# A change to a kernel

A Trainium2 kernel in raw Bass. Each change is traced through the code before it is run; then its result is given, and at the end why.

## The inputs

From the reference program:

~~~python
D_MODEL = 1024
BATCH = 1
SEQ = 128
DEPTH = 2
DEC_BATCH = 1
DEC_SEQ = 512
PAST_LEN = 128
GRID_W = 64
ROPE_BASE = 10000.0
EPS = 1e-6
Q_BLOCK = 128
H_M = 4
DK_M = 64
DV_M = 128
MLSTM_CHUNK = 64
F_BIAS = 3.0
H_A = 8
Q_RANK = 384
KV_RANK = 256
NOPE_A = 64
ROPE_A = 32
V_A = 64
H_D = 4
DK_D = 64
DV_D = 128
D_FF = 4 * D_MODEL
IN_SPLITS = (H_M * DK_M, H_M * DK_M, H_M * DV_M, H_M * DV_M, 4 * H_M,
             Q_RANK, KV_RANK, ROPE_A,
             H_D * 2 * DK_D, H_D * 2 * DK_D, H_D * DV_D,
             3 * D_MODEL)
IN_COLS = (2 * H_M * DK_M + 2 * H_M * DV_M + 4 * H_M + Q_RANK + KV_RANK + ROPE_A
           + 4 * H_D * DK_D + H_D * DV_D + 3 * D_MODEL)
kernel_name = "hybrid_mlstm_mla_diffattn_dit_step"
~~~

The reference program's inputs, by name, type and shape:

~~~text
x_prompt: float32 [1, 128, 1024]
x_sample: float32 [1, 512, 1024]
c: float32 [1, 1024]
cache_mla_ckv: float32 [1, 2, 128, 256]
cache_mla_krope: float32 [1, 2, 128, 32]
cache_diff_k: float32 [1, 2, 128, 4, 128]
cache_diff_v: float32 [1, 2, 128, 4, 128]
state_mlstm_C: float32 [1, 2, 2, 4, 64, 128]
state_mlstm_n: float32 [1, 2, 2, 4, 64]
state_mlstm_m: float32 [1, 2, 2, 4]
c_ctx: float32 [1024]
w_mod: float32 [2, 1024, 6144]
b_mod: float32 [2, 6144]
norm1_g: float32 [2, 1024]
w_in: float32 [2, 1024, 6832]
mlstm_gate_b: float32 [2, 16]
mlstm_norm_g: float32 [2, 512]
mla_q_norm_g: float32 [2, 384]
mla_w_q_up: float32 [2, 384, 768]
mla_kv_norm_g: float32 [2, 256]
mla_w_kv_up: float32 [2, 256, 1024]
diff_lambda: float32 [2, 4, 64]
diff_norm_g: float32 [2, 512]
w_br_mlstm: float32 [2, 512, 1024]
w_br_mla: float32 [2, 512, 1024]
w_br_diff: float32 [2, 512, 1024]
w_out: float32 [2, 1024, 1024]
norm2_g: float32 [2, 1024]
w_ff1: float32 [2, 1024, 4096]
w_ff2: float32 [2, 4096, 1024]
final_norm_g: float32 [1024]
~~~

## The kernel

This version passes the check below. Parts that the changes do not touch are left out, as marked.

~~~python
import math
from contextlib import ExitStack
import numpy as np
import concourse.bass as bass
from concourse import mybir
D = 1024
CTX, LAT, PAST = 128, 512, 128
DEPTH = 2
T = CTX + LAT
TK = T + PAST
HALF = T // 2
P = 128
KD = D // P
H_M, DK_M, DV_M = 4, 64, 128
H_A, NOPE, ROPE, V_A = 8, 64, 32, 64
Q_RANK, KV_RANK = 384, 256
KQ, KKV = Q_RANK // P, KV_RANK // P
H_D, DK_D, DV_D = 4, 64, 128
D_FF = 4 * D
EPS = 1e-6
GRID_W = 64
ROPE_BASE = 10000.0
# ... lines 23 to 29 stand in the diff
FIRST_BLOCK, DENSE = {}, 0
for _name, _n in STAGES:
    FIRST_BLOCK[_name] = DENSE
    DENSE += _n
BLOCKS = MOD_BLOCKS + DENSE
# ... lines 35 to 43 stand in the diff
              ("ma", H_A * 5), ("merge_a", 16),
              ("dv", 2), ("dq", 4), ("dk", 4), ("da", H_D * 10), ("merge_d", 16),
              ("wout", 8), ("norm2", 1), ("ff", 64)]
FIRST_USE, USES = {}, 0
for _name, _n in USE_STAGES:
    FIRST_USE[_name] = USES
    USES += _n
# ... lines 51 to 53 left out
for _name, _n in SPLIT_STAGES:
# ... lines 55 to 57 left out
FIRST_SQ, SQUARES = {}, 0
for _name, _n in SQ_STAGES:
    FIRST_SQ[_name] = SQUARES
    SQUARES += _n
FIRST_SQ_USED, SQ_USED = {}, 0
for _name, _n in SQ_STAGES:
# ... lines 64 to 69 left out
    at, out = 0, {}
# ... lines 71 to 73 left out
    return out, at
SMALL, SMALL_W = _columns([("bmod", 48), ("n1", 8), ("n2", 8), ("ng_m", 4), ("ng_q", KQ), ("ng_kv", KKV),
                           ("ng_d", 4), ("gb", 2), ("m0row", 1), ("m0", UNITS), ("lam", 256), ("lam_init", 2),
# ... lines 77 to 83 stand in the diff
    d, h = divmod(u, H_M)
    return d, h, 64 * (h % 2), h // 2, 32 * d + h
def trunk(nc, xT, condT, consts, small_d, past_d, w_d, yT, o_ckv, o_kr, o_dk, o_dv, o_C, o_n, o_m):
# ... lines 87 to 89 left out
    with ctx:
        base = [(nc.sbuf_base + 63) // 64 * 64]
        def at(name, shape, offset, dt=f32):
            return nc.alloc_sbuf_tensor_at(name, shape, dt, offset=offset)
        def sb(name, shape, dt=f32):
            off = base[0]
            base[0] += (int(np.prod(shape[1:])) * 4 + 63) // 64 * 64
            return at(name, shape, off, dt)
        def sem(name):
            return ctx.enter_context(nc.semaphore(name))
        x = sb("x", [P, KD, T])
        act_hi, act_lo = sb("act_hi", [P, KD, T], f32r), sb("act_lo", [P, KD, T], f32r)
        raw = sb("raw", [P, RAW, BLK])
        w_hi, w_lo = sb("w_hi", [P, SPLIT, BLK], f32r), sb("w_lo", [P, SPLIT, BLK], f32r)
        y_at = base[0]
        y = sb("y", [P, KD, T])
# ... lines 106 to 115 stand in the diff
        stage = sb("stage", [P, 2, T])
        A0 = base[0]
        qm, km = at("qm", [P, 2, T], A0), at("km", [P, 2, T], A0 + 5120)
# ... lines 119 to 130 left out
        acq = at("acq", [P, KQ, T], A0 + 35840)
# ... lines 132 to 143 left out
        two = ctx.enter_context(nc.psum_tensor("two", [P, 2, 512], f32))
        last_two = ctx.enter_context(nc.psum_tensor("last_two", [P, 2, 512], f32))
        one = [last_two[:, b, :] for b in range(2)]
        def c_(name, rows_=slice(0, P)):
            return cst[rows_, CONST[name][0]:CONST[name][1]]
# ... lines 149 to 155 stand in the diff
        C0 = s_("C0").rearrange("p (a e) -> p a e", e=DV_M)
        g_half, g_diff, neg_lam = cols[:, 0:4], cols[:, 4:8], cols[:, 8:9]
        lam_tmp = cols[:, 9:12]
        neg_max, row_sum = cols[:, 12:16], cols[:, 16:20]
        raw_loaded = [sem(f"raw_loaded{i}") for i in range(RAW)]
        mod_block_used = sem("mod_block_used")
        split_ready, block_used = sem("split_ready"), sem("block_used")
        ready, free = [sem("ready_a"), sem("ready_b")], [sem("free_a"), sem("free_b")]
# ... lines 164 to 169 stand in the diff
        sq_ready, sq_used = sem("sq_ready"), sem("sq_used")
        rs_ready, rs_used = sem("rs_ready"), sem("rs_used")
        whole, hi_done, lo_done = sem("whole"), sem("hi_done"), sem("lo_done")
        src_ready = sem("src_ready")
        vm_ready, qk_ready, mo_ready = sem("vm_ready"), sem("qk_ready"), sem("mo_ready")
        gate_rows, soft_rows, rows_ready, expm_ready = sem("gate_rows"), sem("soft_rows"), sem("rows_ready"), sem("expm_ready")
        colsT_ready, colsT_copied = sem("colsT_ready"), sem("colsT_copied")
        bc_ready, bc_copied, w_inter_ready, qw_ready = sem("bc_ready"), sem("bc_copied"), sem("w_inter_ready"), sem("qw_ready")
        arg_ready, e_ready, a_ready, a_used = sem("arg_ready"), sem("e_ready"), sem("a_ready"), sem("a_used")
        num_ready, num_copied = sem("num_ready"), sem("num_copied")
        kw_ready, state_ready, state_copied = sem("kw_ready"), sem("state_ready"), sem("state_copied")
        rden_ready = sem("rden_ready")
        gate_ready, y_done = sem("gate_ready"), sem("y_done")
        past_loaded = sem("past_loaded")
        raw_kept, roped = sem("raw_kept"), sem("roped")
        kv_norm_done, k_rope_done, kn_copied = sem("kv_norm_done"), sem("k_rope_done"), sem("kn_copied")
        qnope_copied, v_copied = sem("qnope_copied"), sem("v_copied")
        maxed, exped, p_ready = sem("maxed"), sem("exped"), sem("p_ready")
        pT_ready, pT_copied, o_ready, o_copied = sem("pT_ready"), sem("pT_copied"), sem("o_ready"), sem("o_copied")
        relu_ready, relu_used = sem("relu_ready"), sem("relu_used")
        x_updated, y_final = sem("x_updated"), sem("y_final")
# ... lines 191 to 195 left out
        def wait_free(pe, l, i, more=0):
            pe.wait_ge(free[i % 2], l * (USES // 2) + more + i // 2 + 1)
        def wait_ready(e, l, i, more=0):
            e.wait_ge(ready[i % 2], l * (USES // 2) + more + i // 2 + 1)
# ... lines 200 to 206 left out
        LATE = 4
# ... lines 208 to 211 left out
        block = ctx.enter_context(nc.Block())
        @block.sync
        def _(sp):
# ... lines 215 to 237 stand in the diff
        @block.gpsimd
# ... lines 239 to 261 stand in the diff
            def block_start(l, b, more=0):
                pe.wait_ge(split_ready, l * DENSE + more + (b + 1 + RAW))
            def project(l, first_use, first_block, tiles, nk, hi, lo, n=HALF, arrived=None, more_b=0, more_u=0):
                for p in range(tiles * nk):
                    m, k = divmod(p, nk)
                    b, q = divmod(p, 8)
                    slot, col = (first_block + b) % SPLIT, P * q
                    if q == 0:
                        block_start(l, first_block + b, more_b)
                    t, _, _ = buf(first_use + m)
# ... lines 272 to 275 left out
                    for h in range(2):
# ... lines 277 to 280 left out
                        if q == 0 and h == 0:
                            first.then_inc(block_used, 1)
                        mm(ps, wh, al, start=False, stop=False)
                        last = mm(ps, wl, ah, start=False, stop=k == nk - 1)
                    if k == nk - 1:
                        last.then_inc(ready[(first_use + m) % 2], 1)
            def project_tokens(l, first_use, first_block, arrived=None):
# ... lines 288 to 290 left out
                for b in range(4):
                    block_start(l, first_block + b)
                    slot = (first_block + b) % SPLIT
                    if arrived is not None:
                        pe.wait_ge(lo_done, arrived(2 * b + 1))
                    for t in range(5):
                        for kk in range(2):
                            k = 2 * b + kk
                            wh, wl = w_hi[:, slot, 512 * kk:512 * kk + 512], w_lo[:, slot, 512 * kk:512 * kk + 512]
                            ah, al = act_hi[:, k, P * t:P * t + P], act_lo[:, k, P * t:P * t + P]
                            first = mm(outs[t], ah, wh, start=k == 0, stop=False)
                            if t == 0 and kk == 0:
                                first.then_inc(block_used, 1)
                            mm(outs[t], al, wh, start=False, stop=False)
                            last = mm(outs[t], ah, wl, start=False, stop=k == KD - 1)
                        if b == 3 and t in (1, 4):
                            last.then_inc(ready[t // 4], 1)
            def sums(l, use, first_sq, n, per_layer=SQUARES, off=0):
                wait_free(pe, l, use, off)
                for k in range(n):
                    sum_step(l, use, first_sq, n, k)
            def sum_step(l, use, first_sq, n, k):
                t, b, _ = buf(use)
                pe.wait_ge(sq_ready, l * SQUARES + first_sq + k + 1)
                for h in range(2):
                    last = mm(t[:, h, 0:HALF], ones, sq[:, k % 2, h * HALF:(h + 1) * HALF],
                              start=k == 0, stop=k == n - 1)
                last.then_inc(ready[b] if k == n - 1 else sq_used, 1)
            def head_sums(l, name, heads):
                for h in heads:
                    n = HEAD_NORMS[name] + h
                    pe.wait_ge(sq_ready, l * SQUARES + FIRST_SQ[name] + h + 1)
                    if h >= 2:
                        pe.wait_ge(head_sum_free, l * 8 + n - 1)
                    for a in range(2):
# ... lines 326 to 338 stand in the diff
                    for g in range(2):
                        if head_norm and p == 0:
                            head_sums(l, head_norm, (2 * g, 2 * g + 1))
                        project(l, u + g, b + g, 1, KD, act_hi, act_lo)
                    project(l, u + 2, b + 2, 2, 4, o_hi, o_lo,
                            arrived=(lambda k: l * SPLITS + FIRST_SPLIT[split_name] + k + 1) if p == 0 else None)
            def attend(l, name, maps, unit0, head0, q_of, k_of, v_of, heads, prob, probT):
                units = [(h, t) for h in range(heads) for t in range(5)]
                def scores(i):
# ... lines 348 to 350 left out
                    for m in range(maps):
                        use = FIRST_USE[name] + maps * i + m
                        wait_free(pe, l, use)
                        ps, b, _ = buf(use)
                        n = (k1 - k0) // (1 if t == LATE else 2)
                        for c in range((k1 - k0) // n):
                            last = mm(ps[:, c, 0:n], q_of(h, m)[:, q0:q1], k_of(h, m)[:, k0 + c * n:k0 + c * n + n],
                                      start=True, stop=True)
                        last.then_inc(ready[b], 1)
                def turn(i):
# ... lines 361 to 364 left out
                    src = prob[:, maps * (i % 2), :]
                    for c in range(1 if t == LATE else 5):
                        out = two[:, 0, P * c:P * c + P] if c < 4 else two[:, 1, 0:P]
                        last = nc.tensor.transpose(out, src[:, P * c:P * c + P], ident)
                    last.then_inc(pT_ready, 1)
                def values(i):
# ... lines 371 to 375 left out
                    if t == LATE:
                        last = mm(one[1][0:m, 0:CTX], v_of(h, 0), probT[:, i % 2, 0, :], start=True, stop=True)
                    else:
                        for c in range(5):
                            last = mm(one[0][0:m, P * t:P * t + P], v_of(h, c + 1), probT[:, i % 2, c, :],
                                      start=c == 0, stop=c == 4)
                    last.then_inc(o_ready, 1)
# ... lines 383 to 390 left out
            pe.wait_ge(cst_loaded, 32)
            pe.wait_ge(started, 1)
# ... lines 393 to 412 stand in the diff
                    mm(two[:, 1, ROWS * t:ROWS * t + ROWS], rows[0][:, P * t:P * t + P], ident[0:ROWS, 0:ROWS],
                       start=True, stop=True)
                for j in range(2):
                    last = mm(two[:, 0, P * j:P * j + P], km[:, j, 0:CTX], ident, start=True, stop=True)
                last.then_inc(colsT_ready, 1)
                def broadcast(u):
                    if u == 0:
# ... lines 420 to 426 stand in the diff
                def span(u, j):
                    if j == LATE:
                        return 0, CTX
                    return (CTX + P * j, T) if u < H_M else (CTX, CTX + P * (j + 1))
                def m_scores(i):
                    u, j = divmod(i, 5)
                    _, h, par, pair, _ = unit(u)
                    s0, _ = queries(j)
# ... lines 435 to 437 left out
                    t, b, _ = buf(use)
                    mm(t[:, 0, 0:q1 - q0], km[par:par + 64, pair, s0:s0 + P], qm[par:par + 64, pair, q0:q1],
                       start=True, stop=True).then_inc(ready[b], 1)
                def m_values(i):
                    u, j = divmod(i, 5)
                    d, h, par, pair, row = unit(u)
                    if j == 0:
                        pe.wait_ge(qw_ready, l * UNITS + u + 1)
                        if u:
                            pe.wait_ge(num_copied, l * UNITS + u)
# ... lines 448 to 458 left out
                    else:
                        mm(one[0][:, q0 - CTX:q1 - CTX], v, A, start=False, stop=j == 3)
                        mm(big[0][0:ROWS, 1, q0 - CTX:q1 - CTX], den_sel[:, u, :], A, start=False,
                           stop=u == UNITS - 1 and j == 3).then_inc(a_used, 1)
                broadcast(0)
                m_scores(0)
# ... lines 465 to 472 stand in the diff
                pe.wait_ge(mod_kept, l + 1)
                for u in range(UNITS):
                    _, h, _, _, _ = unit(u)
                    mm(two[0:DK_M, u // 4, P * (u % 4):P * (u % 4) + P], kw[:, u, :], vm[:, 0, P * h:P * h + P],
                       start=True, stop=True)
                    last = mm(one[1][0:DK_M, u:u + 1], kw[:, u, :], ones[:, 0:1], start=True, stop=True)
                last.then_inc(state_ready, 1)
# ... lines 480 to 482 left out
                for j in range(UNITS):
# ... lines 484 to 486 left out
                    t, b, _ = buf(use)
                    for h in range(2):
                        last = mm(t[:, h, 0:HALF], row_sel[:, u, :], rows[2][:, h * HALF:(h + 1) * HALF],
                                  start=True, stop=True)
                    last.then_inc(ready[b], 1)
# ... lines 492 to 503 left out
                for i in range(3):
# ... lines 505 to 507 left out
                    for tt in range(2):
                        t = 2 * i + tt
                        for kk in range(KKV):
# ... lines 511 to 516 left out
                            last = mm(ps[:, tt, :], ah, wl, start=False, stop=kk == KKV - 1)
# ... lines 518 to 543 left out
                            more_b=c * 16, more_u=c * 8)
            pe.wait_ge(layer_open, DEPTH + 1)
            sums(DEPTH, 0, 0, KD)
# ... lines 547 to 554 stand in the diff
                        act.wait_ge(sq_used, l * SQ_USED + FIRST_SQ_USED[first_sq] + k - 1)
                    f(sq[:, k % 2, :], ap, ACT.Square).then_inc(sq_ready, 1)
            def inverse_root(l, use, norm, n):
                t, b, _ = buf(use)
                act.wait_ge(rs_used, l * N_NORMS + norm + 1)
                wait_ready(act, l, use)
                f(two_parts(rs[:, :]), halves(t), ACT.Ln, bias=eps, scale=1.0 / n).then_inc(free[b], 1)
                act.drain()
                f(rs[:, :], rs[:, :], ACT.Exp, scale=-0.5).then_inc(rs_ready, 1)
            def head_norms(l, name, tiles, hi, rounded, split_name):
                def square(h):
                    act.wait_ge(src_ready, l * 16 + HEAD_NORMS[name] + h + 1)
                    f(sq[:, h % 2, :], tiles[:, h, :], ACT.Square).then_inc(sq_ready, 1)
                square(0)
                square(1)
                for h in range(4):
                    act.wait_ge(rs_used, l * N_NORMS + NORMS[name] + h + 1)
# ... lines 572 to 584 left out
            def merge(l, name, first_gate):
                for m in range(8):
                    use = FIRST_USE[name] + 4 * (m // 2) + m % 2
                    wait_ready(act, l, use)
                    act.wait_ge(y_done, l * 24 + first_gate + m + 1)
                    t, b, _ = buf(use)
                    f(two_parts(stage[:, m % 2, :]), halves(t), ACT.Tanh, scale=0.5).then_inc(free[b], 1)
                    act.drain().then_inc(gate_ready, 1)
            def attend(l, name, maps, unit0, heads, prob, probT, exp0):
                units = [(h, t) for h in range(heads) for t in range(5)]
                def exps(i):
# ... lines 596 to 598 left out
                    for m in range(maps):
                        use = FIRST_USE[name] + maps * i + m
                        ps, b, _ = buf(use)
# ... lines 602 to 604 left out
                        if t == LATE:
                            out, src = dst[:, 0:CTX], ps[:, 0, 0:CTX]
                        else:
                            out, src = two_parts(dst), halves(ps)
                        f(out, src, ACT.Exp, bias=neg_max[:, col:col + 1],
                          accum_out=row_sum[:, col:col + 1]).then_inc(free[b], 1)
                        act.drain().then_inc(exped, 1)
                def copyT(i):
# ... lines 613 to 617 left out
                    f(probT[:, i % 2, :, :].rearrange("p c q -> p (c q)")[:, 0:n],
                      two[:, :, :].rearrange("p a c -> p (a c)")[:, 0:n], ACT.Copy).then_inc(pT_copied, 1)
# ... lines 620 to 622 left out
                        exps(i + 1)
                    if i >= 1:
                        copyT(i - 1)
# ... lines 626 to 632 stand in the diff
                act.wait_ge(layer_open, l + 1)
# ... lines 634 to 640 stand in the diff
                wait_ready(act, l, FIRST_USE["mv"] + 1)
                f(vm[:, 0:2, :], big[0][:, :, :], ACT.Copy).then_inc(free[0], 1)
                f(vm[:, 2:4, :], big[1][:, :, :], ACT.Copy).then_inc(free[1], 1)
                f(vm[:, 4, :], two[:, 0, :], ACT.Copy).then_inc(vm_ready, 1)
# ... lines 645 to 649 left out
                f(rows[5][:, :], rows[5][:, :], ACT.Ln, bias=ones[0:ROWS, 0:1]).then_inc(soft_rows, 1)
                for name, n, dst, s in (("mq", 2, qm, DK_M ** -0.5), ("mk", 2, km, 1.0)):
                    for m in range(n):
                        wait_ready(act, l, FIRST_USE[name] + m)
                        t, b, _ = buf(FIRST_USE[name] + m)
                        f(two_parts(dst[:, m, :]), halves(t), ACT.Copy, scale=s).then_inc(free[b], 1)
                act.drain().then_inc(qk_ready, 1)
                for m in range(4):
# ... lines 658 to 663 stand in the diff
                act.dma_start(o_m[l, H_M:UNITS, :], rows[1][32:32 + H_M, 0:1]).then_inc(state_stored, 16)
                act.wait_ge(colsT_ready, l + 1)
                f(acol[:, :, :], two[:, 1, 0:5 * ROWS].rearrange("p (t r) -> p t r", r=ROWS), ACT.Copy)
                f(ktok[:, :], two[:, 0, 0:256], ACT.Copy)
                act.drain().then_inc(colsT_copied, 1)
                def unit_start(u):
                    _, h, par, pair, _ = unit(u)
                    act.wait_ge(bc_ready, l * UNITS + u + 1)
# ... lines 672 to 675 left out
                    act.drain().then_inc(bc_copied, 1)
                    if u:
                        act.wait_ge(num_ready, l * UNITS + u)
                    f(qw[par:par + 64, :], nMbc[par:par + 64, CTX:T], ACT.Exp, bias=s_("m0")[par:par + 64, u:u + 1])\
                        .then_inc(w_inter_ready, 1)
                def unit_end(u):
                    act.wait_ge(num_ready, l * UNITS + u + 1)
                    f(num_sb[:, u, CTX:T], one[0][:, :], ACT.Copy)
                    f(num_sb[:, u, 0:CTX], one[1][:, 0:CTX], ACT.Copy).then_inc(num_copied, 1)
                for i in range(40):
                    u, j = divmod(i, 5)
                    if j == 0:
# ... lines 688 to 693 stand in the diff
                unit_end(UNITS - 1)
                act.wait_ge(state_ready, l + 1)
                f(c_new[:, 0:4, :], two[0:DK_M, 0, :].rearrange("p (u e) -> p u e", e=DV_M), ACT.Copy)
                f(c_new[:, 4:8, :], two[0:DK_M, 1, :].rearrange("p (u e) -> p u e", e=DV_M), ACT.Copy)
                f(n_new[:, :], one[1][0:DK_M, 0:UNITS], ACT.Copy).then_inc(state_copied, 1)
# ... lines 699 to 701 left out
                for k in range(KQ):
                    wait_ready(act, l, FIRST_USE["acq"] + k)
                    t, b, _ = buf(FIRST_USE["acq"] + k)
                    f(two_parts(acq[:, k, :]), halves(t), ACT.Copy).then_inc(free[b], 1)
# ... lines 706 to 708 left out
                act.wait_ge(y_done, l * 24 + 8 + 2)
# ... lines 710 to 715 left out
                for k in range(KKV):
                    wait_ready(act, l, FIRST_USE["ckv"] + k)
                    t, b, _ = buf(FIRST_USE["ckv"] + k)
# ... lines 719 to 816 left out
        def _(dve):
# ... lines 818 to 821 left out
            def merge(l, name, first_gate, first):
                for m in range(8):
                    gate, use = first_gate + m, FIRST_USE[name] + 4 * (m // 2) + 2 + m % 2
                    dve.wait_ge(gate_ready, l * 24 + gate + 1)
                    wait_ready(dve, l, use)
                    t, b, _ = buf(use)
                    dst = y[:, m, :] if first else t1[:, :]
                    v.scalar_tensor_tensor(two_parts(dst), two_parts(stage[:, m % 2, :]), 1.0, halves(t), ALU.add,
                                           ALU.mult).then_inc(free[b], 1)
                    dve.drain()
                    if first:
                        dve.drain().then_inc(y_done, 1)
                    else:
                        v.tensor_tensor(y[:, m, :], y[:, m, :], t1[:, :], ALU.add).then_inc(y_done, 1)
                        dve.drain()
            def attend(l, name, maps, unit0, head0, heads, prob, exp0, out_of):
# ... lines 838 to 873 left out
                for i in range(-1, n + 3):
                    if i + 1 < n:
                        maxes(i + 1)
                    if 0 <= i < n:
                        normalise(i)
# ... lines 879 to 893 stand in the diff
            with dve.Fori(0, DEPTH) as l:
                dve.wait_ge(small_loaded, l * 16 + 16)
# ... lines 896 to 899 left out
                v.tensor_reduce(lam_tmp[:, 0:2], t2[:, 0:128].rearrange("p (a d) -> p a d", d=64), AX.X, ALU.add)\
# ... lines 901 to 907 left out
                def keep_mod(a, z, src, scale, j, g):
                    v.tensor_tensor(mod[:, a:z, :], src.rearrange("p (j g) -> p j g", g=2),
                                           s_("bmod")[:, a:z].unsqueeze(2).to_broadcast([P, z - a, 2]), ALU.add)
                    dve.drain()
                    v.scalar_tensor_tensor(scale[:, :, :], mod[:, 8 * j:8 * j + 8, :], 1.0,
                                           s_(g).unsqueeze(2).to_broadcast([P, KD, 2]), ALU.add, ALU.mult)
                    dve.drain()
                dve.wait_ge(rs_ready, l * N_NORMS + NORMS["norm1"] + 1)
# ... lines 916 to 923 stand in the diff
                            last = v.tensor_scalar(stage[:, k % 2, a:b], y[:, k, a:b], scale1[:, k, g:g + 1],
                                                   mod[:, k, g:g + 1], ALU.mult, ALU.add)
                        last.then_inc(whole, 1)
# ... lines 927 to 931 left out
                t, b, _ = buf(use)
                v.tensor_scalar(two_parts(rows[0][:, :]), halves(t)[0:ROWS], s_("gb")[0:ROWS, 0:1], None, ALU.add)
                v.tensor_scalar(two_parts(rows[1][:, :]), halves(t)[64:64 + ROWS], s_("gb")[64:64 + ROWS, 1:2], None,
                                ALU.add).then_inc(free[b], 1)
# ... lines 936 to 985 left out
                def product(i):
                    u, j = divmod(i, 5)
                    _, h, _, _, _ = unit(u)
                    use = FIRST_USE["ms"] + i
                    t, b, _ = buf(use)
# ... lines 991 to 993 left out
                    if i >= 2:
                        pu, pj = divmod(i - 2, 5)
                        if pj == LATE:
                            dve.wait_ge(num_ready, l * UNITS + pu + 1)
                        else:
                            dve.wait_ge(a_used, l * (4 * UNITS) + 4 * pu + pj + 1)
                    v.tensor_tensor(abuf[:, i % 2, 0:n], ebuf[:, i % 2, 0:n], t[:, 0, 0:n], ALU.mult)\
                        .then_inc(free[b], 1)
# ... lines 1002 to 1004 left out
                                        ebuf[:, i % 2, last_col:last_col + 1], None, ALU.mult).then_inc(kw_ready, 1)
                    dve.drain().then_inc(a_ready, 1)
# ... lines 1007 to 1014 stand in the diff
                        product(i)
                    else:
# ... lines 1017 to 1019 left out
                dve.wait_ge(num_ready, l * UNITS + UNITS)
# ... lines 1021 to 1030 left out
                dve.wait_ge(num_copied, l * UNITS + UNITS)
                for h in range(H_M):
                    for d in range(2):
                        u, use = h + H_M * d, FIRST_USE["mr"] + 2 * h + d
                        wait_ready(dve, l, use)
                        t, b, _ = buf(use)
# ... lines 1037 to 1182 left out
def _tiles(w, k0=None):
    kk, n = w.shape
    return w.reshape(kk // P, P, n // P, P).transpose(2, 1, 0, 3)
def _wide(w):
    kk, n = w.shape
    return w.reshape(kk // 256, 2, P, n // 512, 512).transpose(3, 0, 2, 1, 4).reshape(-1, P, BLK)
def _pairs(tiles):
    m, _, k, _ = tiles.shape
    s = tiles.transpose(0, 2, 1, 3).reshape(m * k // 8, 8, P, P)
    return s.transpose(0, 2, 1, 3).reshape(-1, P, BLK)
# ... lines 1193 to 1195 left out
def _blocks(i, l):
    w = i["w_in"][l]
    cut = np.cumsum([256, 256, 512, 512, 16, 384, 256, 32, 512, 512, 512])
    mq, mk, mv, mo, mg, acq, ckv, kr, dq, dk, dv, gates = np.split(w, cut, axis=1)
    mgp = np.zeros((D, P), w.dtype)
# ... lines 1201 to 1204 left out
    qu = i["mla_w_q_up"][l].reshape(Q_RANK, H_A, NOPE + ROPE)
    qn, qr = qu[:, :, :NOPE].reshape(Q_RANK, -1), qu[:, :, NOPE:].reshape(Q_RANK, -1)
    qs = _swap(qr, ROPE)
    qall = np.concatenate([qn, qr[:, :P], qs[:, :P], qr[:, P:], qs[:, P:]], axis=1)
    ku = i["mla_w_kv_up"][l].reshape(KV_RANK, H_A, NOPE + V_A)
    kn, kv = ku[:, :, :NOPE].reshape(KV_RANK, -1), ku[:, :, NOPE:].reshape(KV_RANK, -1)
    def merge(g, br):
# ... lines 1212 to 1226 stand in the diff
    s = np.zeros((P, SMALL_W), np.float32)
    def put(name, a, r=slice(0, P)):
        s[r, SMALL[name][0]:SMALL[name][1]] = a
    for name, key in (("bmod", "b_mod"), ("n1", "norm1_g"), ("n2", "norm2_g"), ("ng_m", "mlstm_norm_g"),
                      ("ng_q", "mla_q_norm_g"), ("ng_kv", "mla_kv_norm_g"), ("ng_d", "diff_norm_g")):
        put(name, _columns_of(i[key][l]))
# ... lines 1233 to 1246 left out
        d, h, par, pair, row = unit(u)
# ... lines 1248 to 1261 left out
def _constants():
    s = np.zeros((P, CONST_W), np.float32)
    def put(name, a, r=slice(0, P)):
        s[r, CONST[name][0]:CONST[name][1]] = a
    t = np.arange(LAT)
    row, col = (t // GRID_W).astype(np.float32), (t % GRID_W).astype(np.float32)
    for name, dim in (("d", DK_D), ("a", ROPE)):
# ... lines 1269 to 1272 left out
        put("cos_" + name, np.tile(np.concatenate([c, c]), (P // dim, 1)))
        sign = [z, -z] if name == "d" else [-z, z]
        put("sin_" + name, np.tile(np.concatenate(sign), (P // dim, 1)))
    p, q = np.arange(P)[:, None], np.arange(P)[None, :]
    put("mask_f", np.where(q >= p, 0.0, NEG))
    put("mask_b", np.where(q <= p, 0.0, NEG))
    put("ident", np.eye(P))
    put("ones", 1.0)
    den, rsel = np.zeros((P, UNITS, ROWS)), np.zeros((P, UNITS, P))
    for u in range(UNITS):
        den[:, u, unit(u)[4]] = 1.0
# ... lines 1284 to 1289 stand in the diff
    import concourse.bacc as bacc
    from concourse.bass_utils import run_bass_kernel_spmd as run
    i = {k: np.asarray(v) for k, v in inputs.items()}
    f32 = mybir.dt.float32
# ... lines 1294 to 1300 stand in the diff
        "in_w": np.stack([_blocks(i, l) for l in range(DEPTH)]),
    }
    outs = {"out_y": (P, KD, T), "out_ckv": (DEPTH, P, KKV, CTX), "out_kr": (DEPTH, ROPE, CTX),
            "out_dk": (DEPTH, P, 4, CTX), "out_dv": (DEPTH, CTX, 512), "out_C": (DEPTH, DK_M, UNITS, DV_M),
            "out_n": (DEPTH, DK_M, UNITS), "out_m": (DEPTH, UNITS, 1)}
# ... lines 1306 to 1319 left out
~~~

## The check

Each version is built for the chip and then run in the instruction-level simulator with its race detector on. The run must end, and the outputs must be finite and agree with the reference within bounds. A version can fail by a data race, a semaphore race, a deadlock, NaN or inf, wrong values, a read of memory that it has not written, or a refusal by the build. The simulator fills memory that was never written with NaN and refuses most reads of bytes that still belong to an earlier tile.

## Change 1, to the kernel above

~~~diff
--- before.py
+++ after.py
@@ -23,7 +23,8 @@
 UNITS = 2 * H_M
 ROWS = 32 + H_M
 BLK = 1024
-MOD_BLOCKS = 6 * D // P
+MOD_BLOCKS = 6 * D * KD // BLK
+MOD_CHUNKS = 6 * D // 512
 FF_CHUNKS = 4
 STAGES = [("mv", 4), ("mg", 1), ("mq", 2), ("mk", 2), ("mo", 4), ("acq", 3), ("merge_m", 12), ("ckv", 2), ("qup", 3), ("kr", 1), ("kvn", 1), ("kvv", 1), ("merge_a", 12),
           ("dv", 4), ("dq", 4), ("dk", 4), ("merge_d", 12), ("wout", 8), ("ff", 64)]
@@ -35,9 +36,15 @@
 RAW, SPLIT = 4, 2
 assert BLOCKS % RAW == 0 and DENSE % SPLIT == 0
 MOD_A, DENSE_A = 16, FIRST_BLOCK["acq"]
-RUNS = [("mod", MOD_A), ("dense", DENSE_A), ("mod", MOD_BLOCKS - MOD_A), ("dense", DENSE - DENSE_A)]
-BEFORE = [0, 0, MOD_A, DENSE_A]
-RUN_START = [0, MOD_A, MOD_A + DENSE_A, MOD_BLOCKS + DENSE_A]
+RUNS = [("mod", MOD_A - 4), ("dense", SPLIT), ("mod", 4), ("dense", DENSE_A - SPLIT),
+        ("mod", MOD_BLOCKS - MOD_A), ("dense", DENSE - DENSE_A)]
+PLACES = {"mod": [], "dense": []}
+ORDER = []
+for _kind, _n in RUNS:
+    for _ in range(_n):
+        PLACES[_kind].append(len(ORDER))
+        ORDER.append((_kind, len(PLACES[_kind]) - 1))
+assert len(ORDER) == BLOCKS
 USE_STAGES = [("norm1", 1), ("mv", 2), ("mg", 1), ("mq", 2), ("mk", 2), ("mo", 4),
               ("ms", UNITS * 5), ("acq", KQ), ("mr", UNITS), ("merge_m", 16),
               ("qn", 1), ("ckv", KKV), ("kn", 1), ("qup", 8), ("kr", 1), ("kvn", 4), ("kvv", 3),
@@ -77,7 +84,7 @@
                            ("fin", 8), ("n0", 4 * ROWS), ("C0", 4 * DV_M)])
 CONST, CONST_W = _columns([("cos_d", LAT), ("sin_d", LAT), ("cos_a", LAT), ("sin_a", LAT), ("mask_f", P),
                            ("mask_b", P), ("ident", P), ("ones", P), ("den_sel", UNITS * ROWS),
-                           ("row_sel", UNITS * P), ("eps", 1)])
+                           ("row_sel", UNITS * P), ("fold_sel", 2), ("eps", 1)])
 PAST_C, PAST_W = _columns([("ckv", KKV * PAST), ("kr", PAST), ("dk", 4 * PAST), ("dv", H_D * DV_D)])
 NEG = -1e30
 def unit(u):
@@ -106,10 +113,11 @@
         num_sb = at("num_sb", [P, UNITS, T], y_at)
         cst = sb("cst", [P, CONST_W])
         small = sb("small", [P, SMALL_W])
-        cond = sb("cond", [P, KD, 2])
+        cond = sb("cond", [P, KD, 32])
         mod = sb("mod", [P, 48, 2])
         scale1, scale2 = sb("scale1", [P, KD, 2]), sb("scale2", [P, KD, 2])
         cols = sb("cols", [P, 32])
+        mod_row = sb("mod_row", [P, 2, 256])
         rs = sb("rs", [P, T])
         sq = sb("sq", [P, 2, T])
         t1, t2 = sb("t1", [P, T]), sq[:, 1, :]
@@ -149,7 +157,7 @@
         def s_(name, rows_=slice(0, P)):
             return small[rows_, SMALL[name][0]:SMALL[name][1]]
         ones, ident = c_("ones"), c_("ident")
-        eps = c_("eps")
+        eps, fold_sel = c_("eps"), c_("fold_sel")
         den_sel = c_("den_sel").rearrange("p (u r) -> p u r", r=ROWS)
         row_sel = c_("row_sel", slice(0, ROWS)).rearrange("p (u c) -> p u c", c=P)
         n0 = s_("n0").rearrange("p (a r) -> p a r", r=ROWS)
@@ -164,6 +172,7 @@
         x_loaded, cst_loaded, small_loaded = sem("x_loaded"), sem("cst_loaded"), sem("small_loaded")
         layer_open, started = sem("layer_open"), sem("started")
         cond_done = sem("cond_done")
+        row_ready, row_copied, row_free = sem("row_ready"), sem("row_copied"), sem("row_free")
         silu_done, mod_kept = sem("silu_done"), sem("mod_kept")
         den_read = sem("den_read")
         head_sum, head_sum_free = sem("head_sum"), sem("head_sum_free")
@@ -215,23 +224,28 @@
             sp.dma_start(x[:, :, :], xT).then_inc(x_loaded, 16)
             sp.wait_ge(started, 1)
             with sp.Fori(0, DEPTH) as l:
-                for r, (kind, n) in enumerate(RUNS):
-                    def load(i, j, count, of_kind, before):
+                place = 0
+                for kind, n in RUNS:
+                    def load(place, i):
+                        of_kind, index = ORDER[place - RAW]
+                        index -= DENSE if place < RAW else 0
                         if of_kind == "mod":
-                            sp.wait_ge(mod_block_used, l * MOD_BLOCKS + count + before)
+                            sp.wait_ge(mod_block_used, l * MOD_BLOCKS + i + (index + 1))
                         else:
-                            sp.wait_ge(split_ready, l * DENSE + count + (before + RAW))
-                        slot = (RUN_START[r] + j) % RAW
-                        sp.dma_start(raw[:, slot, :], w_d[l, i + (RUN_START[r] + j)]).then_inc(raw_loaded[slot], 16)
-                    last_kind, last_n = RUNS[r - 1]
-                    before = BEFORE[r - 1] + last_n - RAW - (DENSE if r == 0 else 0)
-                    for j in range(RAW):
-                        load(0, j, j + 1, last_kind, before)
-                    with sp.Fori(0, n // RAW - 1) as i:
-                        for j in range(RAW):
-                            load(i * RAW + RAW, j, i * RAW, kind, BEFORE[r] + j + 1)
-                    for j in range(n % RAW):
-                        load(n // RAW * RAW, j, n // RAW * RAW - RAW, kind, BEFORE[r] + j + 1)
+                            sp.wait_ge(split_ready, l * DENSE + i + (index + 1 + RAW))
+                        slot = place % RAW
+                        sp.dma_start(raw[:, slot, :], w_d[l, i + place]).then_inc(raw_loaded[slot], 16)
+                    head = min(n, RAW)
+                    for j in range(head):
+                        load(place + j, 0)
+                    if n >= 2 * RAW:
+                        with sp.Fori(0, n // RAW - 1) as i:
+                            for j in range(RAW):
+                                load(place + RAW + j, i * RAW)
+                        head = n // RAW * RAW
+                    for j in range(head, n):
+                        load(place + j, 0)
+                    place += n
             sp.wait_ge(y_final, KD)
             sp.dma_start(yT, x[:, :, :]).then_inc(stored, 16)
             sp.wait_ge(stored, 16)
@@ -239,23 +253,26 @@
         def _(pool):
             pool.wait_ge(cst_loaded, 32)
             with pool.Fori(0, DEPTH) as l:
-                for r in (1, 3):
-                    def split(i, j, more):
-                        place, dense = RUN_START[r] + more + j, BEFORE[r] + more + j
-                        slot, to = place % RAW, dense % SPLIT
-                        pool.wait_ge(raw_loaded[slot], l * (16 * BLOCKS // RAW) + i * 16 + 16 * (place // RAW + 1))
-                        pool.wait_ge(block_used, l * DENSE + i * RAW + (dense + 1))
-                        nc.gpsimd.tensor_tensor(w_hi[:, to, :], raw[:, slot, :],
-                                                ones[:, 0:1].to_broadcast([P, BLK]), ALU.mult)
-                        pool.drain()
-                        nc.gpsimd.tensor_tensor(w_lo[:, to, :], raw[:, slot, :], w_hi[:, to, :].bitcast(f32),
-                                                ALU.subtract).then_inc(split_ready, 1)
-                    n = RUNS[r][1]
-                    with pool.Fori(0, n // RAW) as i:
-                        for j in range(RAW):
-                            split(i, j, 0)
-                    for j in range(n % RAW):
-                        split(0, j, n // RAW * RAW)
+                def split(block, i):
+                    place, to = PLACES["dense"][block], block % SPLIT
+                    slot = place % RAW
+                    pool.wait_ge(raw_loaded[slot], l * (16 * BLOCKS // RAW) + i * 16 + 16 * (place // RAW + 1))
+                    pool.wait_ge(block_used, l * DENSE + i * RAW + (block + 1))
+                    nc.gpsimd.tensor_tensor(w_hi[:, to, :], raw[:, slot, :],
+                                            ones[:, 0:1].to_broadcast([P, BLK]), ALU.mult)
+                    pool.drain()
+                    nc.gpsimd.tensor_tensor(w_lo[:, to, :], raw[:, slot, :], w_hi[:, to, :].bitcast(f32),
+                                            ALU.subtract).then_inc(split_ready, 1)
+                block = 0
+                for n in [n for kind, n in RUNS if kind == "dense"]:
+                    looped = n // RAW * RAW
+                    if looped:
+                        with pool.Fori(0, n // RAW) as i:
+                            for j in range(RAW):
+                                split(block + j, i)
+                    for j in range(looped, n):
+                        split(block + j, 0)
+                    block += n
         @block.tensor
         def _(pe):
             mm = nc.tensor.matmul
@@ -326,13 +343,26 @@
                         last = mm((two, last_two)[h % 2][:, a, 0:HALF], ones, sq[:, h % 2, a * HALF:(a + 1) * HALF],
                                   start=True, stop=True)
                     last.then_inc(head_sum, 1)
-            def mod_tile(l, r, j, i, out):
-                place = RUN_START[r] + j
-                slot = place % RAW
-                pe.wait_ge(raw_loaded[slot], l * (16 * BLOCKS // RAW) + i * 16 + 16 * (place // RAW + 1))
-                for k in range(KD):
-                    last = mm(out, raw[:, slot, P * k:P * k + P], cond[:, k, :], start=k == 0, stop=k == KD - 1)
-                last.then_inc(mod_block_used, 1)
+            def mod_rows(l, c, out):
+                for q in range(4):
+                    place = PLACES["mod"][4 * c + q]
+                    pe.wait_ge(raw_loaded[place % RAW], l * (16 * BLOCKS // RAW) + 16 * (place // RAW + 1))
+                    for kk in range(2):
+                        for half in range(2):
+                            r = 32 * (2 * half + kk)
+                            a = 512 * kk + 256 * half
+                            last = mm(out[r:r + 32, :], cond[:, 2 * q + kk, :], raw[:, place % RAW, a:a + 256],
+                                      start=q == 0, stop=q == 3)
+                    last.then_inc(row_ready if q == 3 else mod_block_used, 1)
+            def mod_fold(l, c, out):
+                pe.wait_ge(row_copied, l * MOD_CHUNKS + c + 1)
+                for j in range(4):
+                    r = slice(64 * (j // 2), 64 * (j // 2) + 64)
+                    last = mm(out[:, 2 * j:2 * j + 2], mod_row[r, c % 2, P * (j % 2):P * (j % 2) + P], fold_sel[r, :],
+                              start=True, stop=True)
+                    if j == 0:
+                        last.then_inc(mod_block_used, 1)
+                last.then_inc(row_free, 1)
             def merge(l, name, o_hi, o_lo, split_name, head_norm=None):
                 for p in range(4):
                     u, b = FIRST_USE[name] + 4 * p, FIRST_BLOCK[name] + 3 * p
@@ -393,20 +423,21 @@
             with pe.Fori(0, DEPTH) as l:
                 pe.wait_ge(silu_done, 1)
                 wait_free(pe, l, FIRST_USE["norm1"])
-                for m in range(MOD_A):
-                    mod_tile(l, 0, m, 0, one[0][:, 2 * m:2 * m + 2])
-                    if m % 2:
-                        sum_step(l, FIRST_USE["norm1"], FIRST_SQ["norm1"], KD, m // 2)
+                for c in range(MOD_A // 4 + 1):
+                    if c < MOD_A // 4:
+                        mod_rows(l, c, two[:, c % 2, 0:256])
+                    if c:
+                        mod_fold(l, c - 1, one[0][:, 8 * c - 8:8 * c])
+                        for k in (2 * c - 2, 2 * c - 1):
+                            sum_step(l, FIRST_USE["norm1"], FIRST_SQ["norm1"], KD, k)
                 def h_arrived(k):
                     return l * SPLITS + FIRST_SPLIT["h1"] + k + 1
                 project_tokens(l, FIRST_USE["mv"], FIRST_BLOCK["mv"], h_arrived)
                 for name, n in (("mg", 1), ("mq", 2), ("mk", 2), ("mo", 4)):
                     project(l, FIRST_USE[name], FIRST_BLOCK[name], n, KD, act_hi, act_lo)
-                def mod_tiles(i):
-                    for m in range(4 * i, 4 * i + 4):
-                        mod_tile(l, 2, m, 0, two[:, 1, 256 + 2 * m:258 + 2 * m])
-                mod_tiles(0)
                 pe.wait_ge(vm_ready, l + 1)
+                mod_rows(l, 4, two[:, 0, 0:256])
+                mod_fold(l, 4, one[1][:, 256:264])
                 pe.wait_ge(qk_ready, l + 1)
                 pe.wait_ge(rows_ready, l + 1)
                 for t in range(5):
@@ -420,7 +451,6 @@
                         pe.wait_ge(colsT_copied, l + 1)
                     else:
                         pe.wait_ge(bc_copied, l * UNITS + u)
-                        mod_tiles(u)
                     mm(two[:, 0, :], row_sel[:, u, :], rows[4][:, CTX:T], start=True, stop=True)
                     mm(two[:, 1, 0:CTX], row_sel[:, u, :], rows[4][:, 0:CTX], start=True, stop=True)\
                         .then_inc(bc_ready, 1)
@@ -465,8 +495,13 @@
                 for i in range(40):
                     if i + 1 < 40:
                         m_scores(i + 1)
-                    if i % 5 == 1 and i // 5 + 1 < UNITS:
-                        broadcast(i // 5 + 1)
+                    u = i // 5
+                    if i % 5 == 1 and u + 1 < UNITS:
+                        pe.wait_ge(bc_copied, l * UNITS + u + 1)
+                        mod_rows(l, 5 + u, two[:, 0, 0:256])
+                    if i % 5 == 3 and u + 1 < UNITS:
+                        mod_fold(l, 5 + u, one[1][:, 264 + 8 * u:272 + 8 * u])
+                        broadcast(u + 1)
                     m_values(i)
                 pe.wait_ge(kw_ready, l * UNITS + UNITS)
                 pe.wait_ge(num_copied, l * UNITS + UNITS)
@@ -547,8 +582,10 @@
         @block.scalar
         def _(act):
             f = nc.scalar.activation
-            def squares(l, first_sq, first_src, tiles, sources_wait=True):
+            def squares(l, first_sq, first_src, tiles, sources_wait=True, only=None):
                 for k, ap in enumerate(tiles):
+                    if only is not None and k not in only:
+                        continue
                     if sources_wait is not None:
                         act.wait_ge(src_ready, sources_wait(k))
                     if k >= 2:
@@ -626,7 +663,7 @@
             act.dma_start(cst[:, :], consts).then_inc(cst_loaded, 16)
             act.dma_start(cond[:, :, :], condT).then_inc(cst_loaded, 16)
             act.wait_ge(cst_loaded, 32)
-            f(mod[:, 0:KD, :], cond[:, :, :], ACT.Tanh, scale=0.5).then_inc(cond_done, 1)
+            f(t1[:, 0:32 * KD].rearrange("p (k g) -> p k g", g=32), cond[:, :, :], ACT.Tanh, scale=0.5).then_inc(cond_done, 1)
             act.wait_ge(x_loaded, 16)
             act.wait_ge(started, 1)
             with act.Fori(0, DEPTH) as l:
@@ -634,7 +671,13 @@
                 act.dma_start(small[:, :], small_d[l]).then_inc(small_loaded, 16)
                 act.wait_ge(lam_sums, l + 1)
                 f(lam_tmp[:, 0:2], lam_tmp[:, 0:2], ACT.Exp).then_inc(lam_exps, 1)
-                squares(l, FIRST_SQ["norm1"], 0, [x[:, k, :] for k in range(KD)], None)
+                def keep_row(c, src):
+                    act.wait_ge(row_ready, l * MOD_CHUNKS + c + 1)
+                    act.wait_ge(row_free, l * MOD_CHUNKS + c + 1)
+                    f(mod_row[:, c % 2, :], src, ACT.Copy).then_inc(row_copied, 1)
+                for c in range(MOD_A // 4):
+                    squares(l, FIRST_SQ["norm1"], 0, [x[:, k, :] for k in range(KD)], None, (2 * c, 2 * c + 1))
+                    keep_row(c, two[:, c % 2, 0:256])
                 inverse_root(l, FIRST_USE["norm1"], NORMS["norm1"], D)
                 round_tiles(l, "h1", [(act_hi[:, k, :], stage[:, k % 2, :]) for k in range(KD)])
                 wait_ready(act, l, FIRST_USE["mv"])
@@ -658,6 +701,7 @@
                     wait_ready(act, l, FIRST_USE["mo"] + m)
                     t, b, _ = buf(FIRST_USE["mo"] + m)
                     f(two_parts(mo_th[:, m, :]), halves(t), ACT.Tanh, scale=0.5).then_inc(free[b], 1)
+                keep_row(4, two[:, 0, 0:256])
                 act.wait_ge(rows_ready, l + 1)
                 f(rows[5][:, :], rows[1][:, :], ACT.Exp, scale=-1.0).then_inc(expm_ready, 1)
                 act.dma_start(o_m[l, 0:H_M, :], rows[1][0:H_M, CTX - 1:CTX]).then_inc(state_stored, 16)
@@ -688,6 +732,8 @@
                         if u:
                             unit_end(u - 1)
                         unit_start(u)
+                    if j == 2 and u + 1 < UNITS:
+                        keep_row(5 + u, two[:, 0, 0:256])
                     act.wait_ge(arg_ready, l * 40 + i + 1)
                     n = CTX if j == LATE else (LAT - P * j if u < H_M else P * (j + 1))
                     f(ebuf[:, i % 2, 0:n], ebuf[:, i % 2, 0:n], ACT.Exp).then_inc(e_ready, 1)
@@ -879,15 +925,16 @@
                     if i >= 3:
                         outputs(i - 3)
                 dve.drain()
-            for s, n in ((split_ready, RAW), (block_used, 1), (free[0], 1), (free[1], 1), (rs_used, 1), (y_done, 2), (relu_used, 2)):
+            for s, n in ((split_ready, RAW), (block_used, 1), (free[0], 1), (free[1], 1), (row_free, 2), (rs_used, 1), (y_done, 2), (relu_used, 2)):
                 v.memset(cols[:, 0:1], 0.0).then_inc(s, n)
                 dve.drain()
             v.memset(cols[:, 0:1], 0.0).then_inc(started, 1)
             dve.wait_ge(cst_loaded, 32)
             dve.wait_ge(cond_done, 1)
-            v.scalar_tensor_tensor(mod[:, 0:KD, :], mod[:, 0:KD, :], 1.0, cond[:, :, :], ALU.add, ALU.mult)
+            silu = t1[:, 0:32 * KD].rearrange("p (k g) -> p k g", g=32)
+            v.scalar_tensor_tensor(silu, silu, 1.0, cond[:, :, :], ALU.add, ALU.mult)
             dve.drain()
-            v.tensor_scalar(cond[:, :, :], mod[:, 0:KD, :], 0.5, None, ALU.mult).then_inc(silu_done, 1)
+            v.tensor_scalar(cond[:, :, :], silu, 0.5, None, ALU.mult).then_inc(silu_done, 1)
             dve.wait_ge(x_loaded, 16)
             dve.drain()
             v.memset(cols[:, 0:32], 0.0).then_inc(layer_open, 1)
@@ -916,8 +963,8 @@
                 for k in range(KD):
                     v.tensor_tensor(y[:, k, :], x[:, k, :], rs[:, :], ALU.mult)
                 dve.drain().then_inc(rs_used, 1)
-                dve.wait_ge(mod_block_used, l * MOD_BLOCKS + MOD_A)
-                keep_mod(0, MOD_A, one[0][:, 0:2 * MOD_A], scale1, 1, "n1")
+                dve.wait_ge(row_free, l * MOD_CHUNKS + 2 + MOD_A // 4)
+                keep_mod(0, 2 * KD, one[0][:, 0:4 * KD], scale1, 1, "n1")
                 for k in range(KD + 1):
                     if k < KD:
                         for g, a, b in GROUPS:
@@ -1007,8 +1054,8 @@
                 argument(0)
                 for i in range(40):
                     if i == 36:
-                        dve.wait_ge(mod_block_used, l * MOD_BLOCKS + MOD_BLOCKS)
-                        keep_mod(MOD_A, 48, two[:, 1, 256:320], scale2, 4, "n2")
+                        dve.wait_ge(row_free, l * MOD_CHUNKS + 2 + MOD_CHUNKS)
+                        keep_mod(2 * KD, 6 * KD, one[1][:, 256:256 + 8 * KD], scale2, 4, "n2")
                         dve.drain().then_inc(mod_kept, 1)
                     if i % 5 != 4 and i + 1 < 40:
                         argument(i + 1)
@@ -1212,15 +1259,15 @@
         gt, bt = _pairs(_tiles(gates[:, D * g:D * g + D])), _pairs(_tiles(br))
         return [b for p in range(4) for b in (gt[2 * p], gt[2 * p + 1], bt[p])]
     f1, f2 = _pairs(_tiles(i["w_ff1"][l])), i["w_ff2"][l]
-    w_mod = _pairs(_tiles(i["w_mod"][l]))
-    out = [w_mod[:MOD_A], _wide(mv)] + [_pairs(_tiles(a)) for a in (mgp, mq, mk, mo)]
-    out += [w_mod[MOD_A:], _pairs(_tiles(acq)), merge(0, i["w_br_mlstm"][l])]
+    out = [_wide(mv)] + [_pairs(_tiles(a)) for a in (mgp, mq, mk, mo, acq)] + [merge(0, i["w_br_mlstm"][l])]
     out += [_pairs(_tiles(a)) for a in (ckv, qall, krp, kn)] + [_wide(kv)]
     out += [merge(1, i["w_br_mla"][l]), _wide(dv), _pairs(_tiles(dq)), _pairs(_tiles(dk))]
     out += [merge(2, i["w_br_diff"][l]), _pairs(_tiles(i["w_out"][l]))]
     for c in range(FF_CHUNKS):
         out += [f1[8 * c:8 * c + 8], _pairs(_tiles(f2[D * c:D * c + D]))]
-    return np.concatenate([np.stack(o) if isinstance(o, list) else o for o in out])
+    kinds = {"mod": _wide(i["w_mod"][l]),
+             "dense": np.concatenate([np.stack(o) if isinstance(o, list) else o for o in out])}
+    return np.stack([kinds[kind][index] for kind, index in ORDER])
 def _columns_of(a):
     return a.reshape(-1, P).T
 def _small(i, l):
@@ -1284,6 +1331,7 @@
         rsel[unit(u)[4], u, :] = 1.0
     put("den_sel", den.reshape(P, -1))
     put("row_sel", rsel.reshape(P, -1))
+    put("fold_sel", (np.arange(P)[:, None] % 32 == np.arange(2)[None, :]))
     put("eps", EPS)
     return s
 def kernel(**inputs):
@@ -1294,7 +1342,8 @@
     tokens = np.concatenate([i["x_prompt"][0], i["x_sample"][0]])
     arrays = {
         "in_x": np.ascontiguousarray(tokens.reshape(T, KD, P).transpose(2, 1, 0)),
-        "in_cond": np.ascontiguousarray(np.stack([i["c_ctx"], i["c"][0]]).reshape(2, KD, P).transpose(2, 1, 0)),
+        "in_cond": np.ascontiguousarray(np.pad(np.stack([i["c_ctx"], i["c"][0]]), ((0, 30), (0, 0)))
+                                        .reshape(32, KD, P).transpose(2, 1, 0)),
         "in_const": _constants(),
         "in_small": np.stack([_small(i, l) for l in range(DEPTH)]),
         "in_past": np.stack([_past(i, l) for l in range(DEPTH)]),
~~~

### Trace

1. Hunks in order.
- Constants: MOD_BLOCKS is rewritten, MOD_CHUNKS added; RUNS becomes six runs, with PLACES and ORDER replacing BEFORE and RUN_START.
- CONST gains fold_sel. cond grows to [P, 8, 32], and mod_row [P, 2, 256] is new.
- Semaphores row_ready, row_copied and row_free are new.
- SP load loop and Pool split loop are rewritten over ORDER and PLACES.
- PE: mod_tile becomes mod_rows and mod_fold. The prologue uses two[:, c % 2, 0:256] and one[0]; later chunks use two[:, 0, 0:256] and one[1][:, 256:320].
- ACT: squares gains `only`; keep_row copies PSUM to mod_row. The condition's tanh goes to t1.
- DVE: row_free seeded with 2; silu in t1; keep_mod waits on row_free.
- Host: block order, wide w_mod, fold_sel, padded cond.

2. Numbers. MOD_BLOCKS = 6*1024*8/1024 = 48, as before, and MOD_CHUNKS = 12. The dense stages sum to 144, so BLOCKS = 192. DENSE_A = 4+1+2+2+4 = 13. The runs are mod 12, dense 2, mod 4, dense 11, mod 32, dense 131, summing to 192.
Places: mod 0..11 at 0..11; dense 0, 1 at 12, 13; mod 12..15 at 14..17; dense 2..12 at 18..28; mod 16..47 at 29..60; dense 13..143 at 61..191.

3. Arithmetic of the new product. Is cond a legal stationary operand for 32 output rows? `out[r:r+32, :]` has r = 0, 64, 32, 96 for (kk, half), one quadrant each, and cond[:, k, :] has 32 columns. Each quadrant starts at q == 0 and accumulates four products. The Trainium skill's PSUM page states that has_written is cleared per bank and written quadrant, so the four open groups do not clear one another.
The fold takes 64 rows and fold_sel picks p % 32 == g, so it adds both kk parts of one half. Column P*(j%2) within half j//2 is output tile j. The padded rows give silu(0) = 0. The arithmetic holds.

4. Who writes mod_row before the fold reads it? keep_row does: `f(mod_row[:, c % 2, :], src, ACT.Copy).then_inc(row_copied, 1)`, and mod_fold waits row_copied >= c+1. For reuse, keep_row(2) waits row_free >= 3, which is the seed 2 plus fold 0. Bank two[0] is rewritten by mod_rows(2) only after fold 0 has waited for copy 0. t1 holds 640 columns and silu needs 256. These close.

5. mod_block_used now lags, since q == 3 increments row_ready instead. Can a load overtake its reader? Rows(0) gives 3; rows(1) gives 4, 5, 6; fold(0) gives 7; rows(2) gives 8, 9, 10; fold(1) gives 11. A load over mod 3 waits for 4, reached when mod 4's products finish. The Trainium skill states that matmuls complete in program order, so mod 3 has been read. The count never exceeds the blocks read, so no overwrite follows.

6. Does that lag block the first loads, in layer 0?
- Places 0..3 wait on the previous layer's counts, which the seed of RAW on split_ready satisfies: index 143-144 = -1 gives a wait of 4 at place 3.
- Places 4..7 wait for 1, 2, 3, 4. Place 7 needs 4, met by rows(1) q = 0 on place 4.
- Places 8, 9 wait for 5, 6, met in rows(1).
- Place 10 waits for 7, met by fold(0), which needs only ACT's copy of chunk 0.
- Place 11 waits for 8, met by rows(2) q = 0.
- Places 12, 13 wait for 9, 10, met in rows(2).
- Place 14 waits for 11, met by fold(1), issued before rows(3).
- Place 15 waits for 12, met by rows(3) q = 0 on place 14.
ACT keeps pace: squares 2 and 3 wait for sum steps 0 and 1, which PE issues after fold(0). No block so far.

7. Place 16 reuses slot 0, held by place 12, which is dense 0. The load waits split_ready >= 0+1+4 = 5. The seed gives 4, so one split is needed. Pool's split(0, 0) waits raw_loaded for place 12 and `block_used >= 1`. The DVE seed is `(block_used, 1)`, so it runs and split_ready becomes 5. Place 16 loads, and rows(3) q = 2 can run.

8. Place 17 reuses slot 1, held by place 13, which is dense 1. `of_kind, index = ORDER[place - RAW]` gives ("dense", 1), so `sp.wait_ge(split_ready, l * DENSE + i + (index + 1 + RAW))` asks for 6. That needs split(1, 0). Pool waits there `pe`-side progress: `pool.wait_ge(block_used, l * DENSE + i * RAW + (block + 1))` asks for 2 at block = 1. Does anything raise block_used to 2 before PE finishes the prologue?
The printed increments are the seed of 1, project's `first.then_inc(block_used, 1)`, and project_tokens' increment at t == 0 and kk == 0. The first in PE order is project_tokens on mv, placed after the whole `for c in range(MOD_A // 4 + 1)` loop. mod_rows and mod_fold raise only row_ready, mod_block_used and row_free, and sum_step raises sq_used or ready. So block_used stays at 1.

9. PE in that loop at c = 3 runs mod_rows(l, 3, ...). At q = 3 it takes `place = PLACES["mod"][15]`, which is 17, and waits for slot 1 at 16*(17//4+1) = 80. Loads into slot 1 are places 1, 5, 9, 13 and 17, so exactly the fifth load is required.
The cycle is: PE waits for place 17; SP waits for split_ready 6; Pool waits for block_used 2; that increment belongs to PE's first dense product, behind PE's own wait.

10. Could the two split slots relax this? The slots are two, but the count lets block b be split only once block b-1 has started on PE. Only one dense block can therefore be split ahead, while the order demands two. The short run has `looped = 0`, so i = 0 and no loop offset changes the number; the mod run of four has no SP Fori either. In the old order all 16 mod blocks stood at places 0..15, so no prologue load depended on a split of its own layer. The new order introduces the dependence.

11. Remaining places. keep_mod waits row_free 2+4 = 6 and later 2+12 = 14, matching 4 and 12 folds. During the units, fold u writes one[1] after row_copied for chunk 5+u, which ACT raises at j == 2, after unit_end(u-1) at j == 0 has read one[1]. Rows into two[:, 0, 0:256] wait bc_copied for unit u. cond and mod_row grow the partition by about 3 KiB; the total cannot be formed from the printed lines.

12. Weighing: the prologue's accesses are ordered and its operands legal, with no fault met before place 17. The cycle of steps 8 and 9 does not depend on timing and is met in layer 0. The forecast is that PE, SP and Pool wait on each other for ever, with ACT and DVE stalled behind them.

Verdict before the run: it deadlocks (chance of passing: 3 in 100).

### Result

The version failed with a data race.

~~~text
PsumBankConflict: PSUM bank conflict (core 0): PE WRITE(last_two) and the earlier PE WRITE(last_two) both use PSUM bank 6, partitions 0-31, and nothing orders them: the earlier instruction is PE instruction #34 and engine PE is only synchronized with PE instructions through #20. PSUM collision: two Tensor Engine matmuls from different row tiles (stationary operands at SBUF partitions 0 and 64, tiling mode 64x128) write the same PSUM bank quadrant (partitions 0-127 and 0-127) without ordering. The PE array runs different row tiles of one tiling mode concurrently; on trn2 this is NRT error 1004 (PSUM_COLLISION) at 4 or more fp32 columns per matmul and silently wrong sums at 1-2 columns.
Prior Instruction I-813 :  PE Matmult out=[dt.float32@last_two_set+2:[[1024, 128], [1, 2]]] in=[dt.float32@cst_57_set+3872:[[3875, 64], [1, 2]], dt.float32@mod_row_64_set+128:[[512, 64], [1, 128]]] start_tensor_calc=True stop_tensor_calc=True tile_size=(64, 128) tile_position=(0, 0) 
Current Instruction I-814 :  PE Matmult out=[dt.float32@last_two_set+4:[[1024, 128], [1, 2]]] in=[dt.float32@cst_57_set+251872:[[3875, 64], [1, 2]], dt.float32@mod_row_64_set+32768:[[512, 64], [1, 128]]] start_tensor_calc=True stop_tensor_calc=True tile_size=(64, 128) tile_position=(64, 0) 
~~~

## Trying a fix

The message sets I-813 (columns 2:4, stationary `mod_row_64` partitions 0-63) against I-814 (columns 4:6, partitions 64-127). These are `j` = 1 and 2 of `mod_fold`, whose new line `r = slice(64 * (j // 2), ...)` makes row tiles 0 and 64 write `last_two` bank 6 unordered. Later folds would do the same in `one[1]`. A repair must contract all 128 partitions, with a selector zero on the other half; separate banks would disturb `keep_mod`. Behind it stands the deadlock of steps 8 and 9: place 17 needs dense 1 split, which needs `block_used` 2, raised only after the prologue. Thirteen mod blocks before the two dense ones make place 17 reuse dense 0's slot. Seeding `block_used` higher would free a split slot too early.

~~~diff
--- before.py
+++ after.py
@@ -37,5 +37,5 @@
 assert BLOCKS % RAW == 0 and DENSE % SPLIT == 0
 MOD_A, DENSE_A = 16, FIRST_BLOCK["acq"]
-RUNS = [("mod", MOD_A - 4), ("dense", SPLIT), ("mod", 4), ("dense", DENSE_A - SPLIT),
+RUNS = [("mod", MOD_A - 3), ("dense", SPLIT), ("mod", 3), ("dense", DENSE_A - SPLIT),
         ("mod", MOD_BLOCKS - MOD_A), ("dense", DENSE - DENSE_A)]
 PLACES = {"mod": [], "dense": []}
@@ -85,5 +85,5 @@
 CONST, CONST_W = _columns([("cos_d", LAT), ("sin_d", LAT), ("cos_a", LAT), ("sin_a", LAT), ("mask_f", P),
                            ("mask_b", P), ("ident", P), ("ones", P), ("den_sel", UNITS * ROWS),
-                           ("row_sel", UNITS * P), ("fold_sel", 2), ("eps", 1)])
+                           ("row_sel", UNITS * P), ("fold_sel", 4), ("eps", 1)])
 PAST_C, PAST_W = _columns([("ckv", KKV * PAST), ("kr", PAST), ("dk", 4 * PAST), ("dv", H_D * DV_D)])
 NEG = -1e30
@@ -358,7 +358,7 @@
                 pe.wait_ge(row_copied, l * MOD_CHUNKS + c + 1)
                 for j in range(4):
-                    r = slice(64 * (j // 2), 64 * (j // 2) + 64)
-                    last = mm(out[:, 2 * j:2 * j + 2], mod_row[r, c % 2, P * (j % 2):P * (j % 2) + P], fold_sel[r, :],
-                              start=True, stop=True)
+                    g = 2 * (j // 2)
+                    last = mm(out[:, 2 * j:2 * j + 2], mod_row[:, c % 2, P * (j % 2):P * (j % 2) + P],
+                              fold_sel[:, g:g + 2], start=True, stop=True)
                     if j == 0:
                         last.then_inc(mod_block_used, 1)
@@ -1332,5 +1332,5 @@
     put("den_sel", den.reshape(P, -1))
     put("row_sel", rsel.reshape(P, -1))
-    put("fold_sel", (np.arange(P)[:, None] % 32 == np.arange(2)[None, :]))
+    put("fold_sel", (p // 64 * 32 + p % 32 == np.array([[0, 1, 32, 33]])))
     put("eps", EPS)
     return s
~~~

Every fold now uses one full-height row tile, and all partitions of `mod_row` are written, so the zero weights meet finite data. Dense 0 and 1 stand at places 13 and 14; place 17 asks for `split_ready` 5, which the seed and split 0 give. Place 18 waits for 6, but only dense work needs it. `cst` grows by 8 bytes, inside its 64-byte rounding. The remaining risk is a hidden race in the left-out unit code around `one[1]`. Chance of passing: 82 in 100.

The patched version passed the check.

The pass bears out the two repairs together, the fold and the order of the runs: neither the collision nor a deadlock remains, though no run tested either repair alone and the patched version was not run on a chip. The patch cures the fault without an added wait. It gives up one place of the early dense loads, 13 and 14 for 12 and 13. The forecast's "only dense work needs it" is false: SP issues loads in order, so mod places 29 to 60 stand behind place 18 too. Its "A repair must contract all 128 partitions" is too strict: a wait by PE for the completion of the `j` = 1 product before it issues `j` = 2 would order the two row tiles as well.

## Why change 1 failed

The rule is in the message and in the Trainium skill's PSUM page: different row tiles may not access one bank at the same time, and software must order them. Disjoint columns do not help, and TensorE completing in program order does not cover this case. Before the change, `mod_tile` contracted over all 128 partitions, so its products shared one row tile.

The second rule is that an engine's wait must not depend on work that the same engine issues later. Before the change all 16 prologue mod blocks stood at places 0 to 15, so none of their loads waited for a split of its own layer.

A chip would be harmed by the collision too: each matmul of a fold writes two fp32 columns, a size for which the message names silently wrong sums.

The trace in hindsight. Step 3 went wrong. It checked the fold by arithmetic alone: "The fold takes 64 rows and fold_sel picks p % 32 == g". It examined `has_written` and quadrants for `mod_rows` but never asked which row tile each fold used. The slice `r` and the shared `out` showed it. Step 12's "no fault met before place 17" repeats the error, since fold 0 comes earlier.

The cycle in steps 7 to 10 holds on recount, but the failing run stopped at the collision before reaching it. The patched version removes both faults in one run, so its pass fits the cycle being real and does not prove it.

To carry over. When a change adds matmuls that contract over fewer than 128 partitions, list each one's start partition and output bank. Two different row tiles of one tiling mode writing one bank and quadrant need a synchronisation between them, even at disjoint columns.
